# A change to a kernel

A Trainium2 kernel in Tile. Each change is traced through the code before it is run; then its result is given, and at the end why.

## The inputs

From the reference program:

~~~python
D_MODEL = 1024
BATCH = 1
SEQ = 1024
DEPTH = 1
MLA_HEADS = 8
QK_NOPE = 64
QK_ROPE = 32
V_DIM = 64
Q_LORA = 384
KV_LORA = 256
ROPE_BASE = 10000.0
Q_BLOCK = 128
MLA_OUT = MLA_HEADS * V_DIM
RWKV_HEADS = 8
RWKV_HEAD = 64
RWKV_DIM = RWKV_HEADS * RWKV_HEAD
DECAY_LORA = 64
AAA_LORA = 64
GATE_LORA = 128
LNX_EPS = 64e-5
N_DIR = 2
N_BRANCH = 2
MLA_IN = Q_LORA + KV_LORA + QK_ROPE
RWKV_IN = 3 * RWKV_DIM + N_DIR * DECAY_LORA + N_DIR * AAA_LORA + GATE_LORA
GATE_IN = N_BRANCH * D_MODEL
IN_DIM = MLA_IN + RWKV_IN + GATE_IN
N_GROUPS = 4
EXPERTS_PER_GROUP = 8
N_EXPERTS = N_GROUPS * EXPERTS_PER_GROUP
TOP_K = 2
D_EXPERT = 256
MOE_BLOCK = 128
NORM_EPS = 1e-6
DEPTH_2 = 2
N_MIXERS = 2
HEAD_DIM = 64
N_Q_HEADS = D_MODEL // HEAD_DIM
N_KV_HEADS = N_Q_HEADS // 4
GQA_GROUP = N_Q_HEADS // N_KV_HEADS
WINDOW = 128
BLOCK = 128
ROT_DIM = HEAD_DIM // 4
ROPE_THETA = 500000.0
LRU_WIDTH = D_MODEL
LRU_BLOCKS = 4
LRU_BLOCK_W = LRU_WIDTH // LRU_BLOCKS
CONV_WIDTH = 4
def setup_inputs(seed=0):
    out = dict(first_inputs(seed))
    for name, value in second_inputs(seed + 1).items():
        if name != "x":
            out[name + "_2"] = value
    return out
def setup_inputs(seed=0):
    import zlib
    import numpy as np
    out = dict(_drawn_inputs(seed))
    spreads = {}
    factors = {'q_norm_g': 8.0,
     'kv_norm_g': 8.0,
     'k_k': 62.824,
     'lnx_g': 29.592,
     'lnx_b': 29.685,
     'gate_b': 8.0,
     'router_group_b': 23.763,
     'router_expert_b': 27.484,
     'attn_sink_2': 64.0,
     'lru_b_rgate_2': 56.771,
     'lru_b_igate_2': 33.373,
     'w_up': 3.797,
     'a0': 4.512,
     'k_a': 6.872,
     'r_k': 3.189,
     'norm_ffn_g': 6.366}
    for name, (base, spread) in spreads.items():
        noise = np.random.default_rng([zlib.crc32(name.encode()), seed]).standard_normal(out[name].shape)
        drawn = base * np.exp(spread * noise) if base else spread * noise
        out[name] = __import__('jax').numpy.asarray(drawn.astype(out[name].dtype))
    for name, factor in factors.items():
        out[name] = (out[name] * factor).astype(out[name].dtype)
    return out
~~~

## The kernel

This version passes the check below. Parts that the changes do not touch are left out, as marked.

~~~python
from contextlib import ExitStack
import numpy as np
import concourse.bass as bass
import concourse.tile as tile
from concourse import mybir
F32 = mybir.dt.float32
F32R = mybir.dt.float32r
BF16 = mybir.dt.bfloat16
I32 = mybir.dt.int32
AF = mybir.ActivationFunctionType
OP = mybir.AluOpType
AX = mybir.AxisListType
T = 1024
D = 1024
KD = D // 128
NPAIR = 4
CH = 64
# ... lines 18 to 72 left out
def _vectors(i):
    cols, o = [], 0
    def add(name, a):
# ... lines 76 to 79 left out
        cols.append(a)
# ... lines 81 to 92 left out
def arrays(i):
# ... lines 94 to 101 left out
    order = list(range(1536, 1920))
    for p in range(4):
        for s in range(3):
            order += [512 * s + 128 * p + c for c in range(128)]
    idx = [RW0 + c for c in order] + list(range(640))
# ... lines 107 to 121 left out
    for h in range(8):
        n, r, w = wq[:, h, :64], wq[:, h, 64:], wq[:, h, sw]
        hq.append(np.concatenate([r, w, n] if h % 2 else [n, r, w], 1))
# ... lines 125 to 164 left out
    a["w13"] = _chunks(np.concatenate([i["w1"][0], i["w3"][0]], 2))
    a["w2"] = np.ascontiguousarray(i["w2"][0].reshape(32, 2, 128, 1024).transpose(0, 2, 1, 3)).reshape(32, 128, 2048)
    return a
class Prog:
    def __init__(self, tc, A):
        self.tc, self.nc, self.A = tc, tc.nc, A
    def consts(self, pool, temp):
        nc = self.nc
        tiles = []
        for p, n in ((temp, "cstb"), (pool, "cst")):
            t = p.tile([128, self.A[n].shape[1]], F32, name=n)
            nc.sync.dma_start(t, self.A[n])
            tiles.append(t)
# ... lines 178 to 214 left out
    def v(self, name, j=None):
        o, n = VOFF[name]
        if j is None:
            return self.vec[:, o:o + n]
        return self.vec[:, o + j:o + j + 1]
    def split(self, hi, lo, src):
        return self.nc.scalar.activation(hi, src, AF.Copy), self.nc.vector.tensor_sub(lo, src, hi.bitcast(F32))
# ... lines 222 to 233 left out
    def mm3(self, ps, lh, ll, rh, rl, first, last):
        t = self.nc.tensor
        t.matmul(ps, lh, rh, start=first, stop=False)
        t.matmul(ps, lh, rl, start=False, stop=False)
        t.matmul(ps, ll, rh, start=False, stop=last)
    def order(self, later, first):
        self.tc.add_manual_dep(later.ins, first.ins.name, mybir.DependencyInfo(
            mybir.DependencyClass.NoSync, mybir.DependencyReason.DATA), reason="one accumulation at a time")
# ... lines 242 to 264 left out
def s1(P, hpool, wpool, psum, dbg=None):
    nc, A = P.nc, P.A
# ... lines 267 to 281 left out
def z_tile(P, spool, psum, hT, m, use):
    nc = P.nc
    hh, hl = hT
    raw = spool.tile([128, KD, 128], F32, name="w_raw", bufs=1)
    nc.sync.dma_start(raw, P.A["w_in"][m].rearrange("p (k c) -> p k c", c=128))
    wh = spool.tile([128, KD, 128], F32R, name="w_hi")
    wl = spool.tile([128, KD, 128], F32R, name="w_lo")
    P.split(wh, wl, raw)
# ... lines 290 to 295 left out
def phase_a(P, zpool, spool, psum, hT, after=lambda j: None):
# ... lines 297 to 310 left out
    for m in range(37):
# ... lines 312 to 323 left out
        elif m < 20:
# ... lines 325 to 337 left out
            src = pt[:, 0:16].rearrange("p (b o) -> p b o", o=2)[:, :, 0]
            if j in (0, 3):
                nc.vector.tensor_copy(P.sms[:, w], src)
            else:
                nc.vector.tensor_add(P.sms[:, w], P.sms[:, w], src)
# ... lines 343 to 367 left out
class Rwkv:
    def __init__(self, P, pool, big, tmp, pc):
        self.P, self.pool, self.big, self.tmp, self.pc = P, pool, big, tmp, pc
# ... lines 371 to 379 left out
    def own(self, dram, pool, psw):
# ... lines 381 to 387 left out
        for b in range(4):
            t = pool.tile([128, NH, 128], F32, name=f"bd{b}", bufs=1)
            self.P.nc.gpsimd.memset(t, 0.0)
            self.bd.append(t)
    def ps(self, u=None):
        if not isinstance(u, int):
            return (self.pc if u is None else u).tile([128, 2, 512], F32, name="pc")[:, 0]
# ... lines 395 to 400 left out
    def load(self, name, src, g):
        t = self.t(name)
        self.P.nc.sync.dma_start(t, src[:, HT * g:HT * g + HT])
        return t
# ... lines 405 to 407 left out
    def stats(self, src, scale, u=None):
        P, nc, ps = self.P, self.P.nc, self.ps(u)
        for b in range(4):
            nc.tensor.matmul(ps[:, 2 * b:2 * b + 2], src[:, 128 * b:128 * b + 128], P.c("h2"), start=True, stop=True)
# ... lines 412 to 415 left out
        P, nc, ps = self.P, self.P.nc, self.ps(u)
# ... lines 417 to 422 left out
    def keys(self, p, g):
        P, nc, tmp = self.P, self.P.nc, self.tmp
        k = self.load("k", P.zr[3 * p + 1], g)
# ... lines 426 to 435 left out
        P, nc, ps = self.P, self.P.nc, self.ps(0)
# ... lines 437 to 455 left out
    def gram(self, lb, AR, da, mask, dr):
        P, nc = self.P, self.P.nc
        for g in range(2):
# ... lines 459 to 464 left out
            if mask is None:
# ... lines 466 to 469 left out
    def prep(self, p, d, g):
        P, nc, pool, tmp = self.P, self.P.nc, self.pp, self.pp
# ... lines 472 to 492 left out
        W = self.t("t0")
        nc.scalar.activation(W, cum, AF.Exp, scale=-CDEC)
# ... lines 495 to 497 left out
        k = self.load("k", P.zr[3 * p + 1], tg)
        kn = self.load("nkk", P.kn[p], tg)
# ... lines 500 to 505 left out
        r = self.load("r", P.zr[3 * p], tg)
# ... lines 507 to 521 left out
        v = self.load("v", P.zr[3 * p + 2], tg)
# ... lines 523 to 537 left out
    def inverse(self, p):
        P, nc, pool = self.P, self.P.nc, self.pp
# ... lines 540 to 546 left out
        at = lambda u, h, b: slice(32 * u + 16 * h + 8 * b, 32 * u + 16 * h + 8 * b + 8)
        for u in units:
            for h, b in part:
                nc.sync.dma_start(Ld[at(u, h, b)], L[u, rows(h, b), :, 32 * b:32 * b + 32].rearrange("j c t -> c j t"))
# ... lines 551 to 562 left out
        for u in units:
# ... lines 564 to 569 left out
            for x, t in ((0, Xn), (1, XT)):
                for h, b in part:
                    nc.sync.dma_start(t[rows(h, b), :, 32 * b:32 * b + 32], E[at(u, h, b), x].rearrange("c i j -> i c j"))
# ... lines 573 to 584 left out
    def finish(self, p, g, u=None):
        P, nc, tmp = self.P, self.P.nc, self.tmp
        y, y1 = self.load("y0", P.yd[p], g), self.load("y1", P.yd[4 + p], 1 - g)
# ... lines 588 to 600 left out
        ks, k1 = self.load("kds", P.kd[2 * p], g), self.load("kd1", P.kd[2 * p + 1], 1 - g)
        nc.vector.tensor_add(ks, ks, k1[:, ::-1])
        bo = self.load("r", P.zr[3 * p], g)
        v = self.load("v", P.zr[3 * p + 2], g)
        sg = self.load("sgd", P.sgd, g)
# ... lines 606 to 616 left out
def rwkv_chain(P, pool, psum, p):
# ... lines 618 to 621 left out
    def mm(ps, terms):
        last = [None, None]
        n = len(terms(0))
        for x in range(n):
            for u in U2:
                l, r = terms(u)[x]
                for h in range(2):
                    i = nc.tensor.matmul(ps[h2[h], h, 64 * u:64 * u + 64], l[h2[h]], r[h2[h]],
                                         start=(x == 0 and u == 0), stop=(x == n - 1), skip_group_check=True)
                    if last[h] is not None:
                        P.order(i, last[h])
# ... lines 633 to 636 left out
    for c in range(NCH):
# ... lines 638 to 642 left out
        A, Rr = (R[:, :, 128 * o + CH * m:128 * o + CH * m + CH] for m in range(2))
# ... lines 644 to 646 left out
        if S is not None:
# ... lines 648 to 652 left out
        mm(ps, lambda u: ([(A[:, u], S[:, u])] if S is not None else []) + [(LA[:, u], VT[:, u])])
# ... lines 654 to 658 left out
        if c < NCH - 1:
# ... lines 660 to 662 left out
            for h in range(2):
                src = ps[h2[h], h, 0:128].rearrange("p (u t) -> p u t", t=CH)
                if S is None:
                    nc.vector.tensor_copy(Sn[h2[h]], src)
                else:
                    nc.vector.tensor_add(Sn[h2[h]], src, SW[h2[h]])
        ps = pst()
        mm(ps, lambda u: ([(S[:, u], Rr[:, u])] if S is not None else []) + [(VT[:, u], MK[:, u]), (Ut[:, u], MB[:, u])])
# ... lines 671 to 676 left out
def mla(P, dram, pool, psum):
    nc, A = P.nc, P.A
    P.om = [dram.tile([128, T], F32, name=f"om{j}") for j in range(4)]
# ... lines 680 to 707 left out
    def keys(pr):
# ... lines 709 to 722 left out
        for g in range(2):
            ps = psum.tile([128, 4, 128], F32, name="pj", tag="pj")
            for b in range(4):
                bs = slice(128 * (4 * g + b), 128 * (4 * g + b) + 128)
                for k in range(2):
                    i = nc.tensor.matmul(ps[:, b], zk[:, k, bs], wv[:, k], start=(k == 0), stop=(k == 1))
                    if k == 0 and b:
                        P.order(i, last)
# ... lines 731 to 747 left out
    for h in range(8):
# ... lines 749 to 761 left out
            bs = slice(128 * (b % 4), 128 * (b % 4) + 128)
            S = psum.tile([128, 512], F32, name="S", bufs=MS)
            P.mm3(S, qh[:, bs], ql[:, bs], kh[:, s], kl[:, s], True, True)
            nc.vector.reduce_max(m[:, b, q:q + 1], S, axis=AX.X)
            nm = pool.tile([128, 1], F32, name="nm", bufs=4)
            nc.vector.tensor_scalar(nm, m[:, b, q:q + 1], -sc, None, op0=OP.mult)
            p = pool.tile([128, 512], F32, name="p", bufs=3)
            nc.scalar.activation(p, S, AF.Exp, bias=nm, scale=sc, accum_out=rs[:, b, q:q + 1])
            return p
        def flip(p, q):
            pp = psum.tile([128, 4, 128], F32, name="pt", bufs=MT)
            for k in range(4):
                nc.tensor.transpose(pp[:, k], p[:, 128 * k:128 * k + 128], P.c("ident"))
            pt = pool.tile([128, 4, 128], F32, name="pts", bufs=2)
            if q:
                nc.scalar.activation(pt, pp, AF.Copy)
            else:
                nc.vector.tensor_copy(pt, pp)
            return pt
        po = None
        def values(b, q, pt):
            nonlocal po, last
            if q == 0:
                po = psum.tile([128, 2, 64], F32, name="po", tag="pj")
            for k in range(4):
                i = nc.tensor.matmul(po[:, q], pt[:, k], V[:, 4 * q + k, 64 * par:64 * par + 64],
                                     start=(k == 0), stop=(k == 3))
                if q and k == 0:
                    P.order(i, last)
                last = i
            if q:
                nc.vector.tensor_copy(O2[:, b], po)
        last = None
        qq = [None]
        todo = [(b, q) for b in range(8) for q in range(2)]
        ps_, pts = {}, {}
        for n in range(len(todo) + 2):
            if n < len(todo):
                ps_[n] = score(*todo[n])
            if 0 <= n - 1 < len(todo):
                pts[n - 1] = flip(ps_.pop(n - 1), todo[n - 1][1])
            if n >= 2:
                values(*todo[n - 2], pts.pop(n - 2))
            if n == 4:
                nq = queries(h, 1)
            if n == 12 and h < 7:
                if par:
                    Vn = keys(pr + 1)
                nq = queries(h + 1, 0)
        mm = pool.tile([128, 8, 1], F32, name="mm", bufs=2)
        nc.vector.tensor_max(mm[:, :, 0], m[:, :, 0], m[:, :, 1])
        nc.vector.tensor_sub(m, m, mm.to_broadcast([128, 8, 2]))
        nc.scalar.activation(m, m, AF.Exp, scale=sc)
        nc.vector.tensor_mul(rs, rs, m)
        nc.vector.tensor_add(mm[:, :, 0], rs[:, :, 0], rs[:, :, 1])
        nc.vector.reciprocal(mm, mm)
        nc.vector.tensor_mul(m, m, mm.to_broadcast([128, 8, 2]))
        nc.vector.tensor_mul(O2, O2, m[:, :, :, None].to_broadcast([128, 8, 2, 64]))
        nc.vector.tensor_add(O[:, :, 64 * par:64 * par + 64], O2[:, :, 0], O2[:, :, 1])
        if par:
            for g in range(2):
                pp = psum.tile([128, 4, 128], F32, name="pj", tag="pj")
                for k in range(4):
                    nc.tensor.transpose(pp[:, k], O[:, 4 * g + k], P.c("ident"))
                ot = pool.tile([128, 512], F32, name="ot", bufs=1)
                nc.scalar.activation(ot, pp.rearrange("p a t -> p (a t)"), AF.Copy)
# ... lines 828 to 847 stand in the diff
        return tuple(t.rearrange("p (n c) -> p n c", n=n) for t in (hi, lo))
    def hold(self, free, n, act, dve):
        self.late = [()] * free + [(act, dve)] * n
def branch_out(P, W, pools, pb, psum, src, done):
    nc, A = P.nc, P.A
    opool, gpool, pool = pools
    for q in range(2):
        s = slice(512 * q, 512 * q + 512)
        oh = opool.tile([128, 8, 512], F32R, name="oh")
        ol = opool.tile([128, 8, 512], F32R, name="ol")
        for j in range(8):
            o = opool.tile([128, 512], F32, name="oraw", bufs=3)
            nc.sync.dma_start(o, src[j][:, s])
            P.split(oh[:, j], ol[:, j], o)
        mh = pool.tile([128, 8, 512], F32R, name="mh")
        ml = pool.tile([128, 8, 512], F32R, name="ml")
        for m2 in range(4):
            wh, wl = W(A["w_br"][m2], 16)
            for i in range(2):
                m = 2 * m2 + i
                p2 = []
                for br in range(2):
                    ps = pb.tile([128, 512], F32, name=f"br{br}", bufs=1 + br)
                    for k in range(4):
                        kk, x = 4 * br + k, 8 * i + 4 * br + k
                        P.mm3(ps, wh[:, x], wl[:, x], oh[:, kk], ol[:, kk], k == 0, k == 3)
                    p2.append(ps)
                t = []
                for br in range(2):
                    g = gpool.tile([128, 512], F32, name="gate", bufs=6)
                    nc.sync.dma_start(g, P.gt[8 * br + m][:, s])
                    nc.vector.scalar_tensor_tensor(g, g, 1.0, p2[br], op0=OP.add, op1=OP.mult)
                    t.append(g)
                nc.vector.tensor_add(t[0], t[0], t[1])
                nc.scalar.activation(mh[:, m], t[0], AF.Copy, scale=0.5)
                nc.vector.scalar_tensor_tensor(ml[:, m], t[0], 0.5, mh[:, m].bitcast(F32), op0=OP.mult,
                                               op1=OP.subtract)
        xs = []
        for n in range(2):
            w = [W(A["w_out"][2 * n + h], 4) for h in range(2)]
            for b in range(4):
                if n == 0:
                    x = pool.tile([128, D], F32, name="x1", bufs=5)
                    nc.sync.dma_start(x, A["x"][4 * q + b])
                    xs.append(x)
                bs = slice(128 * b, 128 * b + 128)
                ps = psum.tile([128, 512], F32, name="wo", bufs=2)
                for k in range(8):
                    wh, wl = w[k // 4]
                    P.mm3(ps, mh[:, k, bs], ml[:, k, bs], wh[:, k % 4], wl[:, k % 4], k == 0, k == 7)
                x = xs[b][:, 512 * n:512 * n + 512]
                nc.vector.tensor_add(x, x, ps)
                if n == 1:
                    done(4 * q + b, xs[b])
def row_scale(P, pool, x, g, bufs=2):
    nc = P.nc
    ss = pool.tile([128, 1], F32, name="n_ss", bufs=4)
    rs = pool.tile([128, 1], F32, name="n_rs", bufs=4)
    out = pool.tile([128, D], F32, name="n_out", bufs=bufs)
    nc.scalar.activation(out, x, AF.Square, accum_out=ss)
    nc.vector.tensor_scalar(ss, ss, 1.0 / D, 1e-6, op0=OP.mult, op1=OP.add)
    P.rsqrt1(pool, rs, ss)
    nc.vector.scalar_tensor_tensor(out, x, rs, g, op0=OP.mult, op1=OP.mult)
    return out
def transpose_rows(P, psum, x, dst):
# ... lines 913 to 917 left out
class Moe1:
    def __init__(self, P, dram, keep, pool, psum):
        nc, A = P.nc, P.A
        self.P, self.pool, self.psum = P, pool, psum
# ... lines 922 to 936 left out
        P, nc = self.P, self.P.nc
# ... lines 938 to 946 left out
    def first(self, x, m, n, name):
        nc, sm = self.P.nc, self.sm
        oh = sm.tile([128, 8, n], F32, name=name)
        io = self.P.c("iota32")[:, None, 0:n].to_broadcast([128, 8, n])
        bc = lambda a: a[:, :, None].to_broadcast([128, 8, n])
        ix = sm.tile([128, 8], F32, name=name + "_ix")
        nc.vector.tensor_tensor(oh, x, bc(m), op=OP.is_lt)
        nc.vector.scalar_tensor_tensor(oh, oh, 64.0, io, op0=OP.mult, op1=OP.add)
        nc.vector.tensor_reduce(ix, oh, axis=AX.X, op=OP.min)
        nc.vector.tensor_tensor(oh, io, bc(ix), op=OP.is_equal)
        return oh
    def route(self, sm):
        P, nc, self.sm = self.P, self.P.nc, sm
# ... lines 960 to 964 left out
        goh = self.first(lgg, gm, 4, "goh")
# ... lines 966 to 976 left out
        oh0 = self.first(sel, m0, 8, "oh0")
        nc.vector.scalar_tensor_tensor(sel, oh0, -1e30, sel, op0=OP.mult, op1=OP.add)
        nc.vector.reduce_max(m1, sel, axis=AX.X)
        oh1 = self.first(sel, m1, 8, "oh1")
# ... lines 981 to 1011 left out
        nc.vector.tensor_single_scalar(ci, ci, 7, op=OP.arith_shift_right)
        xb, end = sm.tile([128, 32], F32, name="xb"), sm.tile([128, 32], F32, name="xend")
        nc.vector.tensor_scalar(xb, ci, 0.0, None, op0=OP.max)
        nc.vector.tensor_tensor_scan(end, P.c("one32"), xb, 0.0, op0=OP.mult, op1=OP.add)
        le = sm.tile([128, 16, 32], F32, name="le")
        nc.vector.tensor_tensor(le, end[:, None, :].to_broadcast([128, 16, 32]),
                                P.c("iota32")[:, 0:16, None].to_broadcast([128, 16, 32]), op=OP.is_le)
        ov = self.keep.tile([128, 2, 16], F32, name="m_ov")
        nc.vector.reduce_sum(ov[:, 0], le, axis=AX.X)
        nc.vector.tensor_mul(le, le, xb[:, None, :].to_broadcast([128, 16, 32]))
        nc.vector.reduce_sum(ov[:, 1], le, axis=AX.X)
        nc.vector.tensor_sub(ov[:, 1], P.c("iota32")[:, 0:16], ov[:, 1])
        nc.vector.tensor_scalar(ov[:, 1], ov[:, 1], 128.0, 128.0, op0=OP.mult, op1=OP.add)
        nc.vector.tensor_scalar(ov[:, 0], ov[:, 0], 31.0, None, op0=OP.min)
        self.ov = ov
        self.oi = self.keep.tile([1, 8], I32, name="m_oi")
        nc.vector.tensor_copy(self.oi, end[0:1, 31:32].to_broadcast([1, 8]))
    def fetch(self, pm, a1):
        P, nc, pool = self.P, self.P.nc, self.pool
        oh = pool.tile([128, 8, 128], BF16, name="m_oh", bufs=2)
        nc.vector.tensor_tensor(oh, P.iota1[:, None, :].to_broadcast([128, 8, 128]),
                                pm[:, :, None].to_broadcast([128, 8, 128]), op=OP.is_equal)
        ps = self.psum.tile([128, 512], F32, name="mi", bufs=1)
        for b in range(8):
            nc.tensor.matmul(ps[:, 0:6], oh[:, b], a1(b), start=(b == 0), stop=(b == 7))
        e = pool.tile([128, 1], F32, name="m_e", bufs=4)
        nc.vector.tensor_scalar(e, ps[:, 0:1], 0.5, 4096.0, op0=OP.is_lt, op1=OP.mult)
        sums = pool.tile([128, 2], F32, name="m_sums", bufs=4)
        nc.vector.reduce_sum(sums, ps[:, 0:6].rearrange("p (a c) -> p a c", c=3), axis=AX.X)
        ix = pool.tile([128, 1], I32, name="m_ix", bufs=4)
        nc.vector.scalar_tensor_tensor(ix, e, -1.0, sums[:, 0:1], op0=OP.add, op1=OP.add)
        xg = pool.tile([128, D], F32, name="m_xg", bufs=2)
        nc.gpsimd.memset(xg, 0.0)
        nc.gpsimd.indirect_dma_start(out=xg, out_offset=None, in_=self.h2,
                                     in_offset=bass.IndirectOffsetOnAxis(ap=ix[:, :1], axis=0),
                                     bounds_check=T - 1, oob_is_err=False)
        return ix, sums[:, 1:2], split_rows(P, pool, self.psum, xg)
    def expert(self, e):
        return self.fetch(self.pb[:, :, e], lambda b: self.a1[:, b, e])
    def hidden(self, xt, w):
        P, nc, pool = self.P, self.P.nc, self.pool
        xh, xl = xt
        ps = self.psum.tile([128, 512], F32, name="g1", bufs=2)
        for k in range(8):
            wh, wl = w[k // 4]
            P.mm3(ps, xh[:, k], xl[:, k], wh[:, k % 4], wl[:, k % 4], k == 0, k == 7)
        hid = pool.tile([128, 256], F32, name="m_hid", bufs=2)
        nc.scalar.activation(hid, ps[:, 0:256], AF.Silu)
        nc.vector.tensor_mul(hid, hid, ps[:, 256:512])
        return hid
    def output(self, hid, w, ix, gate):
        P, nc, pool = self.P, self.P.nc, self.pool
        pt = self.psum.tile([128, 4, 128], F32, name="th", bufs=1)
        for k in range(2):
            nc.tensor.transpose(pt[:, k], hid[:, 128 * k:128 * k + 128], P.c("ident"))
        hh, hl = (pool.tile([128, 2, 128], F32R, name=n, bufs=2) for n in ("m_hh", "m_hl"))
        P.split(hh, hl, pt[:, 0:2])
        wh, wl = w
        y = pool.tile([128, D], F32, name="m_y", bufs=2)
        for n in range(2):
            ps = self.psum.tile([128, 512], F32, name="g2", bufs=2)
            for k in range(2):
                P.mm3(ps, hh[:, k], hl[:, k], wh[:, 2 * k + n], wl[:, 2 * k + n], k == 0, k == 1)
            nc.scalar.activation(y[:, 512 * n:512 * n + 512], ps, AF.Copy, scale=gate)
        nc.gpsimd.indirect_dma_start(out=self.x1, out_offset=bass.IndirectOffsetOnAxis(ap=ix[:, :1], axis=0),
                                     in_=y, in_offset=None, bounds_check=T - 1, oob_is_err=False,
                                     compute_op=OP.add)
    def experts(self, W, dram):
        A = self.P.A
        first = lambda e: [W(A["w13"][e, j], 4) for j in range(2)]
        w, f, h = first(0), {0: self.expert(0)}, {}
        self.overflow(W, dram)
        for e in range(33):
            if e < 32:
                if e:
                    w = first(e)
                if e < 31:
                    f[e + 1] = self.expert(e + 1)
                ix, gate, xt = f.pop(e)
                h[e] = (self.hidden(xt, w), ix, gate)
            if e:
                hid, ix, gate = h.pop(e - 1)
                self.output(hid, W(A["w2"][e - 1], 4), ix, gate)
    def overflow(self, W, dram):
        P, nc, pool, A = self.P, self.P.nc, self.pool, self.P.A
        pmd, a1d = dram.tile([128, 8, 32], F32, name="m_pmd"), dram.tile([128, 8, 32, 6], BF16, name="m_a1d")
        ovd = dram.tile([128, 2, 16], F32, name="m_ovd")
        n = nc.values_load(self.oi[0:1, 0:1], min_val=0, max_val=15)
        with P.tc.For_i(0, n, 1) as j:
            nc.sync.dma_start(pmd, self.pm)
            nc.sync.dma_start(a1d, self.a1)
            nc.sync.dma_start(ovd, self.ov)
            o = pool.tile([128, 2], F32, name="o_ov", bufs=1)
            nc.sync.dma_start(o, ovd[:, 0:2, bass.ds(j, 1)].rearrange("p a o -> p (a o)"))
            oe = pool.tile([1, 8], I32, name="o_e", bufs=1)
            nc.vector.tensor_copy(oe, o[0:1, 0:1].to_broadcast([1, 8]))
            e = nc.values_load(oe[0:1, 0:1], min_val=0, max_val=31)
            pm = pool.tile([128, 8], F32, name="o_pm", bufs=1)
            nc.sync.dma_start(pm, pmd[:, :, bass.ds(e, 1)].rearrange("p b o -> p (b o)"))
            a1 = pool.tile([128, 8, 6], BF16, name="o_a1", bufs=1)
            nc.sync.dma_start(a1, a1d[:, :, bass.ds(e, 1)].rearrange("p b o c -> p b (o c)"))
            pb = pool.tile([128, 8], BF16, name="o_pb", bufs=1)
            nc.vector.tensor_scalar(pb, pm, o[:, 1:2], None, op0=OP.subtract)
            ix, gate, xt = self.fetch(pb, lambda b: a1[:, b])
            one = lambda a: a.rearrange("o p c -> (o p) c")
            w13 = A["w13"].rearrange("e j p c -> j e p c")
            w = [W(one(w13[i][bass.ds(e, 1)]), 4) for i in range(2)]
            hid = self.hidden(xt, w)
            self.output(hid, W(one(A["w2"][bass.ds(e, 1)]), 4), ix, gate)
    def combine(self, b):
        x = self.pool.tile([128, D], F32, name="m_x", bufs=6)
        self.P.nc.sync.dma_start(x, self.x1[128 * b:128 * b + 128])
        return x
def split_rows(P, pool, psum, x):
    xh, xl = (pool.tile([128, 8, 128], F32R, name=n, bufs=2) for n in ("xth", "xtl"))
    transpose_rows(P, psum, x, lambda g, ps: P.split(xh[:, 4 * g:4 * g + 4], xl[:, 4 * g:4 * g + 4], ps))
    return xh, xl
class Norm:
    def __init__(self, P, pool, keep, row):
        self.P, self.pool = P, pool
        self.g, self.b = (keep.tile([128, D], F32, name=f"ln_{n}") for n in "gb")
        for i, t in enumerate((self.g, self.b)):
            P.nc.sync.dma_start(t, P.A["rows"][row + i:row + i + 1].to_broadcast([128, D]))
    def __call__(self, x, out):
        P, nc, pool = self.P, self.P.nc, self.pool
        st = pool.tile([128, 2, 6], F32, name="ln_st", bufs=4)
        mv = pool.tile([128, 2], F32, name="ln_mv", bufs=4)
        for i in range(2):
            nc.vector.bn_stats(st[:, i], x[:, 512 * i:512 * i + 512])
        nc.vector.bn_aggr(mv, st)
        ve = pool.tile([128, 3], F32, name="ln_ve", bufs=4)
        nc.vector.tensor_scalar(ve[:, 0:1], mv[:, 1:2], 1e-5, None, op0=OP.add)
        P.rsqrt1(pool, ve[:, 1:2], ve[:, 0:1])
        nc.vector.scalar_tensor_tensor(ve[:, 2:3], mv[:, 0:1], -1.0, ve[:, 1:2], op0=OP.mult, op1=OP.mult)
        nc.scalar.activation(out, x, AF.Identity, scale=ve[:, 1:2], bias=ve[:, 2:3])
        nc.vector.tensor_mul(out, out, self.g)
        nc.vector.tensor_add(out, out, self.b)
def x_parts(pool):
    return tuple(pool.tile([128, 8, 8, 128], F32R, name=n) for n in ("xTh", "xTl"))
def attention(P, W, pool, psums, xT, xpool, qd):
    nc, A = P.nc, P.A
    pss, psum = psums
    xh, xl = xT
    tab = pool.tile([128, 8, 2, 16], F32, name="a_tab")
    nc.sync.dma_start(tab, A["rope2"])
    sink = pool.tile([128, 16], F32, name="a_sink")
    nc.sync.dma_start(sink, A["sink"].to_broadcast([128, 16]))
    nsink = pool.tile([128, 16], F32, name="a_nsink")
    nc.vector.tensor_scalar(nsink, sink, -1.0, None, op0=OP.mult)
    mask = pool.tile([128, 384], F32, name="a_mask")
    nc.sync.dma_start(mask, A["band"])
# ... lines 1163 to 1203 left out
    class Unit:
# ... lines 1205 to 1238 left out
        def values(self, hd, pt):
# ... lines 1240 to 1242 left out
            for k, x in enumerate(self.kb):
                ins = nc.tensor.matmul(self.po[:, hd], pt[:, k], V[:, x, 64 * g:64 * g + 64], start=(k == 0),
                                       stop=(k == len(self.kb) - 1), skip_group_check=True)
                if self.last is not None:
                    P.order(ins, self.last)
# ... lines 1248 to 1261 left out
    for i in range(len(todo) + 5):
# ... lines 1263 to 1267 left out
        if 0 <= i - 1 < len(todo):
            b, n, hd = todo[i - 1]
            pts[i - 1] = unit[b, n].flip(hd, ps.pop(i - 1))
        if 0 <= i - 2 < len(todo):
            b, n, hd = todo[i - 2]
            unit[b, n].values(hd, pts.pop(i - 2))
        if 0 <= i - 5 < len(todo):
            b, n, hd = todo[i - 5]
            if hd == 7:
                unit.pop((b, n)).out()
    return oh, ol
def load_parts(P, xpool, pool, src):
    oh, ol = x_parts(xpool)
    for q in range(2):
        for j in range(8):
            o = pool.tile([128, 4, 128], F32, name="p_o", bufs=3)
            P.nc.sync.dma_start(o, src[j][:, 512 * q:512 * q + 512].rearrange("p (b t) -> p b t", t=128))
# ... lines 1285 to 1298 left out
    P.nc.vector.scalar_tensor_tensor(out, x, ALPHA, ps, op0=OP.mult, op1=OP.add)
class Moe2:
    def __init__(self, P, keep, pool, psum, layer, x, acc):
        nc, A = P.nc, P.A
        self.P, self.pool, self.psum, self.layer, self.x, self.acc = P, pool, psum, layer, x, acc
# ... lines 1304 to 1310 left out
        P, nc, pool = self.P, self.P.nc, self.pool
# ... lines 1312 to 1322 left out
    def select(self, sm):
        P, nc = self.P, self.P.nc
# ... lines 1325 to 1388 left out
        return act, nc.vector.scalar_tensor_tensor(self.pm, before(sel), 1.0, sel, op0=OP.add, op1=OP.mult)
    def fetch(self, e):
        P, nc, pool = self.P, self.P.nc, self.pool
# ... lines 1392 to 1397 left out
        ix = pool.tile([128, 1], I32, name="e_ix", bufs=4)
        sums = pool.tile([128, 2], F32, name="e_sums", bufs=4)
        nc.vector.reduce_sum(sums, ps[:, 0:6].rearrange("p (a c) -> p a c", c=3), axis=AX.X)
        nc.vector.tensor_copy(ix, sums[:, 0:1])
        xg = pool.tile([128, D], F32, name="e_xg", bufs=2)
        nc.gpsimd.indirect_dma_start(out=xg, out_offset=None, in_=self.x,
                                     in_offset=bass.IndirectOffsetOnAxis(ap=ix[:, :1], axis=0))
        return ix, sums[:, 1:2], split_rows(P, pool, self.psum, xg)
    def hidden(self, xt, wsrc, W, h):
        P, nc, pool = self.P, self.P.nc, self.pool
        xh, xl = xt
        pp = []
        for part in range(2):
# ... lines 1411 to 1416 left out
            pp.append(ps)
        hid = pool.tile([128, 512], F32, name="e_hid", bufs=2)
        nc.scalar.activation(hid, pp[0], AF.Silu)
        nc.vector.tensor_mul(hid, hid, pp[1])
        return hid
    def flip(self, hid):
        P, nc, pool = self.P, self.P.nc, self.pool
        pt = self.psum.tile([128, 4, 128], F32, name="tr", bufs=2)
        for k in range(4):
            nc.tensor.transpose(pt[:, k], hid[:, 128 * k:128 * k + 128], P.c("ident"))
# ... lines 1427 to 1429 left out
    def output(self, hT, wsrc, W, ix, gate):
        P, nc, pool = self.P, self.P.nc, self.pool
        y = pool.tile([128, D], F32, name="e_y", bufs=2)
        for n in range(2):
            ps = self.psum.tile([128, 512], F32, name="g2", bufs=2)
            for q in range(2):
                wh, wl = W(wsrc[2 * n + q], 4)
                hh, hl = hT[q]
                for k in range(4):
                    P.mm3(ps, hh[:, k], hl[:, k], wh[:, k], wl[:, k], q + k == 0, q + k == 4)
            nc.scalar.activation(y[:, 512 * n:512 * n + 512], ps, AF.Copy, scale=gate)
        nc.gpsimd.indirect_dma_start(out=self.acc, out_offset=bass.IndirectOffsetOnAxis(ap=ix[:, :1], axis=0),
                                     in_=y, in_offset=None, compute_op=OP.add)
    def experts(self, W):
        gu, dn = self.P.A["w_gu"][self.layer], self.P.A["w_dn"][self.layer]
        nxt = self.fetch(0)
        for e in range(16):
            ix, gate, xt = nxt
# ... lines 1448 to 1452 left out
            self.output(hT, dn[e], W, ix, gate)
def lru(P, W, pool, psz, psg, xT, ho):
    nc, A = P.nc, P.A
# ... lines 1456 to 1489 left out
    for n in range(4):
        w = W(A["lru_in"][2 * n], 16)
        xc, ch, cl = [], [], []
        for i in range(2):
# ... lines 1494 to 1506 left out
            xc.append(c)
            ch.append(h)
            cl.append(l)
        wg = W(A["lru_g"][n], 16)
        wi = W(A["lru_in"][2 * n + 1], 16)
        for i in range(2):
            m = 2 * n + i
            gate = []
            av, uv, qv = [], [], []
            for d in range(2):
                v = 8 * d + m
                act = []
                for g in range(2):
                    ps = psg.tile([128, 2, 512], F32, name="lg", bufs=2)
                    for k in range(2):
                        x = ((d * 2 + g) * 2 + k) * 2 + i
                        for q in range(2):
                            s = slice(512 * q, 512 * q + 512)
                            P.mm3(ps[:, q], wg[0][:, x], wg[1][:, x], ch[k][:, s], cl[k][:, s], k == 0, k == 1)
                    o = new("l_ri", 3)
                    nc.scalar.activation(o, ps.rearrange("p q t -> p (q t)"), AF.Tanh,
                                         bias=hb[:, 16 * g + v:16 * g + v + 1], scale=0.5)
                    act.append(o)
                r, ig = act
                a = new("l_a", 2)
                nc.scalar.activation(a, r, AF.Exp, scale=ns[:, v:v + 1], bias=ns[:, v:v + 1])
                nc.scalar.activation(r, r, AF.Tanh, scale=sp[:, v:v + 1], bias=sp[:, v:v + 1])
                a2 = new("l_a2", 2)
                nc.scalar.activation(a2, a, AF.Square)
                nc.vector.scalar_tensor_tensor(a2, a2, 1.0, r, op0=OP.add, op1=OP.mult)
                nc.vector.scalar_tensor_tensor(ig, ig, 1.0, xc[i], op0=OP.add, op1=OP.mult)
                av.append(a)
                qv.append(a2)
                uv.append(ig)
            for d in range(2):
                nc.scalar.activation(qv[d], qv[d], AF.Sqrt)
                e = 0 if d == 0 else T - 1
                nc.vector.memset(qv[d][:, e:e + 1], 1.0)
                nc.vector.scalar_tensor_tensor(uv[d], uv[d], 0.5, qv[d], op0=OP.mult, op1=OP.mult)
                rv = (lambda x: x) if d == 0 else (lambda x: x[:, ::-1])
                nc.vector.tensor_tensor_scan(rv(qv[d]), rv(av[d]), rv(uv[d]), 0.0, op0=OP.mult, op1=OP.add)
            nc.vector.tensor_add(qv[0], qv[0], qv[1])
            ge = new("l_ge", 2)
            nc.scalar.activation(ge, project(wi, i), AF.Gelu_apprx_tanh)
            nc.vector.tensor_mul(qv[0], qv[0], ge)
            nc.sync.dma_start(ho[m], qv[0])
def program(nc, tc, A, out):
    P = Prog(tc, A)
    PS, DR = bass.MemoryType.PSUM, bass.MemoryType.DRAM
    def pools(es):
        return lambda name, bufs=1, **k: es.enter_context(
            tc.tile_pool(name=name, bufs=bufs, reuse_waits="tile", **k))
    with ExitStack() as es:
        pool = pools(es)
        dram = es.enter_context(tc.tile_pool(name="dram", bufs=1, space=DR))
        cp = pool("const")
        orw = [dram.tile([128, T], F32, name=f"orw{j}") for j in range(4)]
        with ExitStack() as e:
            P.consts(cp, pools(e)("constb", side="right"))
            branches(P, dram, orw)
        W = Stream(P, pool("raw", 2), pool("parts", 3))
        with ExitStack() as e:
            p = pools(e)
            mk = p("m1keep")
            with ExitStack() as e2:
                p2 = pools(e2)
                s4, pb, ps = [p2(f"s4{x}") for x in "ogx"], p2("psb", space=PS), p2("ps4", space=PS)
                M = Moe1(P, dram, mk, p2("m1rows"), ps)
# ... lines 1575 to 1581 stand in the diff
                W.less()
            xs = [dram.tile([T, D], F32, name=f"xs{l}") for l in range(2)]
            ao = [dram.tile([128, T], F32, name=f"ao{j}") for j in range(8)]
            xe = ExitStack()
            xp = pools(xe)("xT", side="right")
            xT = x_parts(xp)
            with ExitStack() as e2:
                p2 = pools(e2)
                M.pool, ps = p2("m1c", side="right"), p2("psc", space=PS, side="right")
                nc.sync.dma_start(M.g, A["rows"][1:2].to_broadcast([128, D]))
                for b in range(8):
                    x = row_scale(P, M.pool, M.combine(b), M.g, 4)
                    to_columns(P, ps, x, xT, b, xs[0])
        for layer in range(2):
            src = xs[layer]
            w_o = A["lru_out" if layer else "w_o"]
            xm, acc, yd = (dram.tile([T, D], F32, name=f"{n}{layer}") for n in ("xm", "acc", "yd"))
            rows = lambda t, b: t[128 * b:128 * b + 128]
            with ExitStack() as e:
                p = pools(e)
                if layer == 0:
                    qd = dram.tile([16, 128, 2, 4, 128], F32, name="qd")
                    ap, psq = p("att"), p("psq", space=PS, side="right")
                    o = attention(P, W, ap, (p("pss", space=PS), p("psa", space=PS)), xT, xp, qd)
                    def spill(n, b, ps):
                        s = slice(512 * n, 512 * n + 512)
                        x = ap.tile([128, 512], F32, name="p_xh", bufs=2)
                        nc.sync.dma_start(x, rows(src, b)[:, s])
                        residual(P, x, x, ps)
                        nc.sync.dma_start(rows(yd, b)[:, s], x)
                    project_out(P, W, o, psq, 0, w_o, spill)
                else:
                    lru(P, W, p("lru"), p("psz", space=PS), p("psg", space=PS), xT, ao)
            with ExitStack() as e:
                p = pools(e)
                M = Moe2(P, p("m2keep"), None, None, layer, xm, acc)
                with ExitStack() as e2:
                    p2 = pools(e2)
                    M.pool, M.psum = p2("m2rows"), p2("psr", space=PS)
                    norm = Norm(P, M.pool, M.pool, 2 + 4 * layer)
                    ys = {}
                    def done(b):
                        x = M.pool.tile([128, D], F32, name="ln_o", bufs=2)
                        norm(ys.pop(b), x)
                        M.rows(b, x)
                    def direct(n, b, ps):
                        s = slice(512 * n, 512 * n + 512)
                        if n == 0:
                            ys[b] = M.pool.tile([128, D], F32, name="p_x", bufs=5)
                            nc.sync.dma_start(ys[b], rows(src, b))
                        residual(P, ys[b][:, s], ys[b][:, s], ps)
                        if n:
                            done(b)
                    if layer == 0:
                        for b in range(4):
                            ys[b] = M.pool.tile([128, D], F32, name="p_x", bufs=5)
                            nc.sync.dma_start(ys[b], rows(yd, b))
                            done(b)
                    else:
                        o = load_parts(P, xp, M.pool, ao)
                        project_out(P, W, o, M.psum, 0, w_o, direct)
                    project_out(P, W, o, M.psum, 1, w_o, direct)
# ... lines 1644 to 1651 stand in the diff
                    M.experts(W)
                    W.less()
                with ExitStack() as e2:
                    p2 = pools(e2)
                    if layer == 0:
                        xe = ExitStack()
                        xp = pools(xe)("xT", side="right")
                        xT = x_parts(xp)
                    fp, ps = p2("m2f", side="right"), p2("psf", space=PS, side="right")
                    norm = Norm(P, fp, fp, 4 + 4 * layer)
                    for b in range(8):
                        y, x = (fp.tile([128, D], F32, name=n, bufs=4) for n in ("f_y", "f_x"))
                        nc.sync.dma_start(y, acc[128 * b:128 * b + 128])
                        norm(y, x)
                        if layer == 0:
                            to_columns(P, ps, x, xT, b, xs[1])
                        else:
                            nc.sync.dma_start(out[b], x)
def to_columns(P, psum, x, xT, b, rows):
    P.nc.sync.dma_start(rows[128 * b:128 * b + 128], x)
    transpose_rows(P, psum, x, lambda g, ps: P.split(xT[0][:, b, 4 * g:4 * g + 4], xT[1][:, b, 4 * g:4 * g + 4], ps))
def branches(P, dram, orw):
    nc, tc = P.nc, P.tc
    PS = bass.MemoryType.PSUM
    def pools(e):
        return lambda name, bufs=1, **k: e.enter_context(
            tc.tile_pool(name=name, bufs=bufs, reuse_waits="tile", **k))
    with ExitStack() as e:
        right = pools(e)
        p = lambda name, bufs=1, **k: right(name, bufs, side="right", **k)
        P.keep(p("keep"), dram)
        ch, pc = p("ch"), p("pc", space=PS)
        R = Rwkv(P, p("rp"), p("big"), p("tmp", 1), pc)
        def after(m):
            if m in (5, 8, 11, 14):
                j = (m - 5) // 3
                for g in range(2):
                    R.keys(j, g)
                if j:
                    pair(j - 1)
            if m == 16:
                pair(3)
                R.inverse(3)
                finish(0, 0)
                own.close()
                R.big, pc3 = p("fin"), p("pc3", space=PS)
                rwkv_chain(P, p("ch3"), pc3, 3)
                finish(1)
                finish(2)
                finish(3, pc3)
        def pair(j):
            for g in range(2):
                for d in range(2):
                    R.prep(j, d, g)
                    if (g, d) == (0, 0) and j:
                        R.inverse(j - 1)
                        rwkv_chain(P, ch, pc, j - 1)
        def finish(j, u=None):
            for g in range(2):
                nc.sync.dma_start(orw[j][:, HT * g:HT * g + HT], R.finish(j, g, u))
        own = ExitStack()
        po = pools(own)
        R.own(dram, po("prep", side="right"), [po(f"pw{i}", n, space=PS, side="right") for i, n in enumerate(PW)])
        with ExitStack() as e2:
            p2 = pools(e2)
            zps, hp = p2("zps", 2, space=PS), p2("hp")
            with tc.tile_pool(name="s1p", bufs=1) as sp1:
                hT = s1(P, hp, sp1, zps)
            phase_a(P, p2("zp", 2), p2("sp", 2), zps, hT, after)
        with ExitStack() as e2:
            p2 = pools(e2)
            mla(P, dram, p2("ml"), p2("m1", space=PS))
def kernel(**inputs):
# ... lines 1725 to 1728 left out
    A = {k[3:]: nc.dram_tensor(k, v.shape, mybir.dt.from_np(v.dtype), kind="ExternalInput").ap()
# ... lines 1730 to 1735 left out
~~~

## The check

Each version is built for the chip and then run in the instruction-level simulator with its race detector on. The run must end, and the outputs must be finite and agree with the reference within bounds. A version can fail by a data race, a semaphore race, a deadlock, NaN or inf, wrong values, a read of memory that it has not written, or a refusal by the build. The simulator fills memory that was never written with NaN and refuses most reads of bytes that still belong to an earlier tile. Tile gives a tile its slot at its first write; tiles of one tag take their slots in the order in which the code first writes them, while other ready work may be reordered; a deadlock over slots is found when the kernel is built.

## Change 1, to the kernel above

~~~diff
--- before.py
+++ after.py
@@ -828,20 +828,18 @@
                 nc.sync.dma_start(P.om[pr][:, 512 * g:512 * g + 512], ot)
 class Stream:
     def __init__(self, P, raw, parts):
-        self.P, self.raw, self.parts, self.n, self.late = P, [raw], [parts], 0, []
-    def more(self, raw, parts):
-        self.raw.append(raw)
-        self.parts.append(parts)
+        self.P, self.pools, self.parts, self.n, self.late = P, [raw, raw], parts, 0, []
+    def more(self, raw, n):
+        self.pools += [raw] * n
+        self.n = 2
     def less(self):
-        self.raw.pop()
-        self.parts.pop()
+        self.pools = self.pools[0:2]
     def __call__(self, src, n):
-        i = self.n % len(self.raw)
+        raw = self.pools[self.n % len(self.pools)].tile([128, 2048], F32, name="wraw")
         self.n += 1
-        raw = self.raw[i].tile([128, 2048], F32, name="wraw")
         self.P.nc.sync.dma_start(raw, src)
-        hi = self.parts[i].tile([128, 2048], F32R, name="whi")
-        lo = self.parts[i].tile([128, 2048], F32R, name="wlo")
+        hi = self.parts.tile([128, 2048], F32R, name="whi")
+        lo = self.parts.tile([128, 2048], F32R, name="wlo")
         parts = self.P.split(hi, lo, raw)
         for i, first in zip(parts, self.late.pop(0) if self.late else ()):
             self.P.order(i, first)
@@ -1575,7 +1573,7 @@
                 branch_out(P, W, s4, pb, ps, P.om + orw, M.rows)
             with ExitStack() as e2:
                 p2 = pools(e2)
-                W.more(p2("raw2", 2), p2("parts2", 3))
+                W.more(p2("raw2", 8), 8)
                 M.pool, M.psum = p2("m1"), p2("psm1", space=PS)
                 M.route(p2("m1sm"))
                 M.experts(W, dram)
@@ -1644,8 +1642,8 @@
                     xe.close()
                     xe = ExitStack()
                     xw = pools(xe)
-                    W.more(xw("raw2", 2, side="right"), xw("parts2", 3, side="right"))
-                    W.hold(2, 8, *M.select(p2("m2sm")))
+                    W.more(xw("raw2", 8, side="right"), 8)
+                    W.hold(0, 8, *M.select(p2("m2sm")))
                 with xe, ExitStack() as e2:
                     p2 = pools(e2)
                     M.pool, M.psum = p2("m2"), p2("psm2", space=PS)
~~~

### Trace

**Step 1. The diff, hunk by hunk.**
- `Stream.__init__`: the pool list becomes `[raw, raw]`, and `parts` becomes one pool instead of a list.
- `more(raw, n)`: appends the second raw pool n times and sets `self.n = 2`. No second parts pool is taken.
- `less`: cuts the list back to its first two entries.
- `__call__`: `wraw` comes from `self.pools[self.n % len(self.pools)]`; `whi` and `wlo` always come from `self.parts`.
- First MoE call site: `raw2` has 8 buffers, and `parts2` is gone.
- Second MoE call site: the same on the right side, and `W.hold(2, 8, ...)` becomes `W.hold(0, 8, ...)`.

**Step 2. Space.** A `[128, 2048]` F32 tile takes 8192 bytes per partition. Before, each `more` took 2 × 8192 for `raw2` and 3 × 2 × 8192 for `parts2`, which is 65536 bytes. After, `raw2` takes 8 × 8192 = 65536 bytes. The sums are equal at both sites, so the footprint does not grow.

**Step 3. Which raw pool does each call take?** After `more`, the list has 10 entries: indices 0 and 1 are `raw` (2 slots, from `pool("raw", 2)`), and 2 to 9 are `raw2` (8 slots). With `self.n = 2`, calls 1 to 8 take `raw2`, calls 9 and 10 take `raw`, and call 11 (n = 12, index 2) returns to the first `raw2` slot. Each raw tile is read only by the two instructions of `split`, traced in the same call. A reused slot therefore waits only for instructions traced earlier. After `less`, the list is `[raw, raw]` and any n picks `raw`, so no closed pool is named. The raw rotation holds up.

**Step 4. The hold.** `self.late = [()] * free + [(act, dve)] * n` with free 0 yields eight pairs. The first eight W calls after `M.select` then get NoSync edges from their ACT copy and DVE subtract to select's returned instructions. Those are `act` and a `nc.vector.scalar_tensor_tensor`, traced before the splits because arguments are evaluated first. The edges point backward in trace order, so by themselves they make no cycle. The body of `select` is mostly left out; nothing printed shows it using a W result.

**Step 5. How many parts pairs must be live at once?** `pool("parts", 3)` gives tag `whi` three slots and `wlo` three. A slot comes back only after every accessor of its tile, the matmuls included.

In `branch_out`, `wh, wl = W(A["w_br"][m2], 16)` keeps one pair live, and the `w_out` list keeps two. That phase runs before `more`, and in the old code it had only the same three slots. Nothing changes there.

In `lru`, `w` is consumed by code that is partly left out, then `wg` and `wi` are live together. `more` is not in force there either, so the slots remain three as before.

**Step 6. Moe1 in the steady state.** For e = 5: `w = first(e)` makes two pairs, `self.hidden(xt, w)` reads them, then `W(A["w2"][e - 1], 4)` makes one pair that `output` reads. That is three per trip, all read within the trip. The pair made three calls earlier always has its readers traced before the new pair's first write. Trip e = 1 and the last trip, e = 32 (one pair only), are no worse. Three slots serve this loop.

**Step 7. The opening of Moe1.experts.** The lines are:

`w, f, h = first(0), {0: self.expert(0)}, {}`
`self.overflow(W, dram)`

`first(0)` calls W twice: pair 1 takes slot 0 and pair 2 takes slot 1. Their readers are the matmuls of `h[e] = (self.hidden(xt, w), ix, gate)` at e = 0, traced after `overflow` returns. `self.expert(0)` makes no parts pair.

Then `overflow` traces its loop body once under `with P.tc.For_i(0, n, 1) as j`:

`w = [W(one(w13[i][bass.ds(e, 1)]), 4) for i in range(2)]`
`self.output(hid, W(one(A["w2"][bass.ds(e, 1)]), 4), ix, gate)`

Pair 3 takes slot 2. Pair 4 needs slot 0, which pair 1 still owns. Slot 1 is taken too: pair 2 owns it.

**Step 8. Did the older code meet this?** There, the lists had two entries and calls alternated. `first(0)` put one pair in each parts pool, and the loop's three calls put two in one and one in the other. The fullest pool held exactly three and the other two, so no slot had to be recycled between `first(0)` and the loop's end. Five simultaneous pairs fitted six slots. Now five meet three.

**Step 9. Can slot 0 be freed some other way?** Could `hidden` at e = 0 be placed ahead of the loop? Its operands, `f[0]` and `w`, are ready before the loop, so the question is one of scheduling. Its instructions are traced after the `For_i` block has closed, and the loop body is a separate control-flow block with an all-engine barrier at the back edge. Nothing in the printed code moves instructions back across it. Reordering of ready work within straight code does not help pair 4, which is inside the loop. The split of pair 4 thus waits for the release of pair 1, that release waits for `hidden(0)`, and `hidden(0)` waits for the loop to end. The cycle is closed.

Does the trip count n rescue it? Slots are assigned when the kernel is built and the body is always traced, so an n of zero at run time does not remove the demand.

**Step 10. Other buffers across the loop.** `xth` and `xtl` have 2 buffers: `expert(0)` holds one and the loop's `fetch` takes the other. `m_ix` and `m_sums` have 4. These were sized for one outstanding expert, unlike the parts now. The raw tiles for the five calls are n = 2 to 6, all in distinct `raw2` slots.

**Step 11. Moe2.** `output` uses `wh, wl = W(wsrc[2 * n + q], 4)` one pair at a time; the W lines of `hidden` and part of `experts` are left out, so their demand is not settled here. It comes after Moe1 in any case.

**Step 12. Weighing.** Space, raw rotation and the hold edges show no fault. The shrunken `whi`/`wlo` supply does: two pairs held over the overflow loop leave one slot for a body that needs a second pair while the first two are unreleased. The forecast is that the build finds a slot deadlock at the loop's second W call. The remaining doubt is whether the scheduler could hoist `hidden(0)` before the loop.

Verdict before the run: it deadlocks (chance of passing: 8 in 100).

### Result

The version deadlocked.

~~~text
DeadlockException: Deadlock detected!
Tile wraw_15454 (needed by I-15455, InstDMACopy from kernel.py::840) is waiting for a slot of tag 'wraw' (without tag= or offset=, a tile's tag is its name) of pool 'raw' (bufs=2); all of that tag's slots are held by wraw_15115, wraw_15121.
Tile whi_14867 (needed by I-14788, BassTileLoopBlock from kernel.py::1098) is waiting for a slot of tag 'whi' (without tag= or offset=, a tile's tag is its name) of pool 'parts' (bufs=3); only 2 of that tag's slots are held (by whi_14723, whi_14729), but this control-flow block can't start until as many are free as its body uses.
If the tiles on a line above must be live at the same time, raise bufs= for their tag or give some of them another tag.
  line 1730, in kernel: with tile.TileContext(nc, schedule_with_timeline_sim=True) as tc:
~~~

## Trying a fix

Steps 7 to 9 found it: whi_14723 and whi_14729 are the pairs of `first(0)`, and loop block I-14788 cannot start with one of three `parts` slots free. The `raw` line likely follows. Tracing `first(0)` after `overflow` frees all three without enlarging `parts`.

~~~diff
--- before.py
+++ after.py
@@ -1078,6 +1078,7 @@
         A = self.P.A
         first = lambda e: [W(A["w13"][e, j], 4) for j in range(2)]
-        w, f, h = first(0), {0: self.expert(0)}, {}
+        f, h = {0: self.expert(0)}, {}
         self.overflow(W, dram)
+        w = first(0)
         for e in range(33):
             if e < 32:
~~~

The loop now makes its three pairs with no pair outstanding, so three slots suffice even if the block reserves one per call. `expert(0)` stays ahead of the loop and takes no pair; its own buffers are as before. After the loop the order of use is unchanged and no space is added. The remaining risk is the left-out part of Moe2, which may hold more than three pairs. Chance of passing: 85 in 100.

The patched version passed the check.

The pass confirms that tracing `first(0)` after `overflow` removes the slot deadlock; the patched version was not run on a chip. The patch cures the fault for the check. It keeps eight `raw2` buffers, the single `parts` pool and both call sites, and gives up tracing the loads and splits of the first `w13` pairs ahead of the overflow loop. The hold of 0 was not tested alone.

## Why change 1 failed

The message states the deciding rule: a control-flow block "can't start until as many are free as its body uses", and the held pairs of `first(0)` leave one `parts` slot for a body that makes three pairs, two of them live together at its `hidden`.

`hidden` at e = 0 cannot run first: it shares tag `g1` with the loop's `hidden`, whose tile is first written earlier in code order. Before the change, alternation over two `parts` pools protected these lines.

The `raw` line of the message follows from this: the splits that would release wraw_15115 and wraw_15121 write `whi` tiles, which come after the loop's in the order of that tag.

On a chip. The build stops while the instructions are being ordered, so no program exists and nothing reaches a chip.

The trace in hindsight. Steps 7 to 9 decided it.

Step 7, "Pair 3 takes slot 2": the message shows only two slots held, so the block never started. Step 9's "The split of pair 4 thus waits for the release of pair 1" and step 12's "at the loop's second W call" are wrong likewise: the stop is at the block's start.

Step 9, "Nothing in the printed code moves instructions back across it": the held tiles of pool `raw` are first reached at n = 10, after the loop, so later loads did run ahead. What keeps `hidden` at e = 0 behind the loop is the order of tag `g1`, which the trace did not name.

The doubt about hoisting is settled: it did not happen. Steps 4 and 11 rested on left-out lines of `select` and Moe2; the patched version leaves those lines, the hold and the single `parts` pool unchanged and passed, so the check shows no fault there.

To carry over. When a change merges tile pools or cuts their slots, take each control-flow block and each tag of a pool, and add the slots of tiles that its body does not use and that cannot be released before the block to the slots that its body uses; if the sum exceeds the tag's slots, the block cannot start.
